# A change to a kernel

A Trainium2 kernel in Tile. Each change is traced through the code before it is run; then its result is given, and at the end why.

## The reference

~~~python
import jax, jax.numpy as jnp
from jax import lax
import numpy as np
D_MODEL = 1024
BATCH = 1
SEQ = 512
DEPTH = 2
CHUNK = 64
N_MIXERS = 2
N_A_LAYERS = (DEPTH + 1) // 2
N_B_LAYERS = DEPTH // 2
SGU_CHUNK = 2 * CHUNK
SGU_HALF = D_MODEL
SGU_GROUPS = 16
SGU_GROUP_DIM = SGU_HALF // SGU_GROUPS
RWKV_HEAD_DIM = 64
RWKV_HEADS = D_MODEL // RWKV_HEAD_DIM
DECAY_LORA = 64
AAA_LORA = 64
GATE_LORA = 160
GN_EPS = 64e-5
N_SHIFT_MIX = 6
FFN_DIM = 2816
CONV_WIDTH = 3
RMS_EPS = 1e-6
kernel_name = "hybrid_sgu_rwkv7_convffn_trunk"
def rms_norm(x, g):
    xf = x.astype(jnp.float32)
    y = xf * lax.rsqrt(jnp.mean(xf * xf, axis=-1, keepdims=True) + RMS_EPS)
    return (y * g.astype(jnp.float32)).astype(x.dtype)
def sgu_mixer(h, w_in, b_in, g_v, w_s, b_s, w_out):
    B, S, _ = h.shape
    z = jax.nn.gelu(h @ w_in + b_in, approximate=False)
    u, v = jnp.split(z, 2, axis=-1)
    v = rms_norm(v, g_v)
    n_blk = S // SGU_CHUNK
    v = v.reshape(B, n_blk, SGU_CHUNK, SGU_GROUPS, SGU_GROUP_DIM)
    causal = jnp.tril(jnp.ones((SGU_CHUNK, SGU_CHUNK), dtype=bool))
    w_causal = jnp.where(causal[None], w_s, 0)
    v = jnp.einsum('gts,bnsgc->bntgc', w_causal, v) + b_s.T[None, None, :, :, None]
    y = u * v.reshape(B, S, SGU_HALF)
    return y @ w_out
def token_shift(x):
    return jnp.pad(x, ((0, 0), (1, 0), (0, 0)))[:, :-1]
def wkv7_scan(r, w, k, v, a, b):
    B, S, H, N = r.shape
    def step(state, inp):
        r_t, w_t, k_t, v_t, a_t, b_t = inp
        sa = jnp.einsum('bhvk,bhk->bhv', state, a_t)
        state = (state * w_t[:, :, None, :]
                 + sa[..., None] * b_t[:, :, None, :]
                 + v_t[..., None] * k_t[:, :, None, :])
        y_t = jnp.einsum('bhvk,bhk->bhv', state, r_t)
        return state, y_t
    xs = tuple(jnp.swapaxes(t, 0, 1) for t in (r, w, k, v, a, b))
    s0 = jnp.zeros((B, H, N, N), jnp.float32)
    _, ys = lax.scan(step, s0, xs)
    return jnp.swapaxes(ys, 0, 1)
def rwkv7_mixer(h, mu, w_r, w_k, w_v, w_o, w0, w1, w2, a0, a1, a2,
                g1, g2, k_k, k_a, r_k, ln_w, ln_b):
    B, S, D = h.shape
    H, N = RWKV_HEADS, RWKV_HEAD_DIM
    f32 = jnp.float32
    xx = token_shift(h) - h
    xr = h + xx * mu[0]
    xw = h + xx * mu[1]
    xk = h + xx * mu[2]
    xv = h + xx * mu[3]
    xa = h + xx * mu[4]
    xg = h + xx * mu[5]
    r = xr @ w_r
    k = xk @ w_k
    v = xv @ w_v
    w = -jax.nn.softplus(-(w0 + jnp.tanh(xw @ w1) @ w2)) - 0.5
    a = jax.nn.sigmoid(a0 + (xa @ a1) @ a2)
    g = jax.nn.sigmoid(xg @ g1) @ g2
    def heads(t):
        return t.reshape(B, S, H, N).astype(f32)
    kk = heads(k * k_k)
    kk = kk * lax.rsqrt(jnp.maximum(jnp.sum(kk * kk, -1, keepdims=True), 1e-24))
    k = k * (1 + (a - 1) * k_a)
    r_h, k_h, v_h, a_h = heads(r), heads(k), heads(v), heads(a)
    decay = jnp.exp(-jnp.exp(heads(w)))
    y = wkv7_scan(r_h, decay, k_h, v_h, -kk, kk * a_h)
    mean = jnp.mean(y, -1, keepdims=True)
    var = jnp.mean(jnp.square(y - mean), -1, keepdims=True)
    y = ((y - mean) * lax.rsqrt(var + GN_EPS)).reshape(B, S, D)
    y = y * ln_w.astype(f32) + ln_b.astype(f32)
    bonus = jnp.sum(r_h * k_h * r_k.astype(f32), -1, keepdims=True) * v_h
    y = (y + bonus.reshape(B, S, D)).astype(h.dtype)
    return (y * g) @ w_o
def conv_ffn(h, w_up, conv_w, conv_b, w_down):
    S = h.shape[1]
    z = h @ w_up
    zp = jnp.pad(z, ((0, 0), (CONV_WIDTH - 1, 0), (0, 0)))
    z = sum(zp[:, j:j + S] * conv_w[j] for j in range(CONV_WIDTH)) + conv_b
    gate, val = jnp.split(z, 2, axis=-1)
    return (jax.nn.silu(gate) * val) @ w_down
def setup_inputs(seed: int = 0) -> dict:
    key = jax.random.key(seed)
    ks = iter(jax.random.split(key, 40))
    f32 = jnp.float32
    def nrm(shape, scale):
        return jax.random.normal(next(ks), shape, f32) * scale
    def gain(shape):
        return 1.0 + 0.05 * jax.random.normal(next(ks), shape, f32)
    D, NA, NB = D_MODEL, N_A_LAYERS, N_B_LAYERS
    H2, F2 = 2 * SGU_HALF, 2 * FFN_DIM
    return {
        "x": nrm((BATCH, SEQ, D), 1.0),
        "norm_mix_g": gain((DEPTH, D)),
        "norm_ffn_g": gain((DEPTH, D)),
        "norm_final_g": gain((D,)),
        "sgu_w_in": nrm((NA, D, H2), D ** -0.5),
        "sgu_b_in": nrm((NA, H2), 0.02),
        "sgu_g_v": gain((NA, SGU_HALF)),
        "sgu_w_s": nrm((NA, SGU_GROUPS, SGU_CHUNK, SGU_CHUNK), 0.5 * SGU_CHUNK ** -0.5),
        "sgu_b_s": gain((NA, SGU_GROUPS, SGU_CHUNK)),
        "sgu_w_out": nrm((NA, SGU_HALF, D), SGU_HALF ** -0.5),
        "rwkv_mu": jax.random.uniform(next(ks), (NB, N_SHIFT_MIX, D), f32),
        "rwkv_w_r": nrm((NB, D, D), D ** -0.5),
        "rwkv_w_k": nrm((NB, D, D), D ** -0.5),
        "rwkv_w_v": nrm((NB, D, D), D ** -0.5),
        "rwkv_w_o": nrm((NB, D, D), D ** -0.5),
        "rwkv_w0": jax.random.uniform(next(ks), (NB, D), f32, minval=-6.0, maxval=-1.0),
        "rwkv_w1": nrm((NB, D, DECAY_LORA), 0.1 * D ** -0.5),
        "rwkv_w2": nrm((NB, DECAY_LORA, D), 0.1 * DECAY_LORA ** -0.5),
        "rwkv_a0": nrm((NB, D), 0.1),
        "rwkv_a1": nrm((NB, D, AAA_LORA), 0.1 * D ** -0.5),
        "rwkv_a2": nrm((NB, AAA_LORA, D), 0.1 * AAA_LORA ** -0.5),
        "rwkv_g1": nrm((NB, D, GATE_LORA), D ** -0.5),
        "rwkv_g2": nrm((NB, GATE_LORA, D), GATE_LORA ** -0.5),
        "rwkv_k_k": 0.85 + 0.05 * jax.random.normal(next(ks), (NB, D), f32),
        "rwkv_k_a": gain((NB, D)),
        "rwkv_r_k": nrm((NB, RWKV_HEADS, RWKV_HEAD_DIM), 0.1),
        "rwkv_ln_w": gain((NB, D)),
        "rwkv_ln_b": nrm((NB, D), 0.02),
        "ffn_w_up": nrm((DEPTH, D, F2), D ** -0.5),
        "ffn_conv_w": nrm((DEPTH, CONV_WIDTH, F2), CONV_WIDTH ** -0.5),
        "ffn_conv_b": nrm((DEPTH, F2), 0.02),
        "ffn_w_down": nrm((DEPTH, FFN_DIM, D), FFN_DIM ** -0.5),
    }
def reference(x, norm_mix_g, norm_ffn_g, norm_final_g,
              sgu_w_in, sgu_b_in, sgu_g_v, sgu_w_s, sgu_b_s, sgu_w_out,
              rwkv_mu, rwkv_w_r, rwkv_w_k, rwkv_w_v, rwkv_w_o,
              rwkv_w0, rwkv_w1, rwkv_w2, rwkv_a0, rwkv_a1, rwkv_a2,
              rwkv_g1, rwkv_g2, rwkv_k_k, rwkv_k_a, rwkv_r_k, rwkv_ln_w, rwkv_ln_b,
              ffn_w_up, ffn_conv_w, ffn_conv_b, ffn_w_down):
    h = x
    for i in range(DEPTH):
        hn = rms_norm(h, norm_mix_g[i])
        j = i // N_MIXERS
        if i % N_MIXERS == 0:
            h = h + sgu_mixer(hn, sgu_w_in[j], sgu_b_in[j], sgu_g_v[j],
                              sgu_w_s[j], sgu_b_s[j], sgu_w_out[j])
        else:
            h = h + rwkv7_mixer(hn, rwkv_mu[j], rwkv_w_r[j], rwkv_w_k[j], rwkv_w_v[j], rwkv_w_o[j],
                                rwkv_w0[j], rwkv_w1[j], rwkv_w2[j],
                                rwkv_a0[j], rwkv_a1[j], rwkv_a2[j],
                                rwkv_g1[j], rwkv_g2[j], rwkv_k_k[j], rwkv_k_a[j], rwkv_r_k[j],
                                rwkv_ln_w[j], rwkv_ln_b[j])
        h = h + conv_ffn(rms_norm(h, norm_ffn_g[i]), ffn_w_up[i], ffn_conv_w[i],
                         ffn_conv_b[i], ffn_w_down[i])
    return rms_norm(h, norm_final_g)
_drawn_inputs = setup_inputs
def setup_inputs(seed=0):
    import zlib
    import numpy as np
    out = dict(_drawn_inputs(seed))
    spreads = {}
    factors = {'sgu_b_in': 3.023,
     'sgu_g_v': 4.26,
     'rwkv_w1': 8.0,
     'rwkv_w2': 8.0,
     'rwkv_a0': 3.486,
     'rwkv_a1': 8.0,
     'rwkv_a2': 8.0,
     'rwkv_ln_w': 2.834,
     'rwkv_ln_b': 8.0,
     'ffn_conv_b': 2.958}
    for name, (base, spread) in spreads.items():
        noise = np.random.default_rng([zlib.crc32(name.encode()), seed]).standard_normal(out[name].shape)
        drawn = base * np.exp(spread * noise) if base else spread * noise
        out[name] = __import__('jax').numpy.asarray(drawn.astype(out[name].dtype))
    for name, factor in factors.items():
        out[name] = (out[name] * factor).astype(out[name].dtype)
    return out
~~~

## The kernel

This version passes the check below. Parts that the changes do not touch are left out, as marked.

~~~python
import math
from contextlib import ExitStack
import numpy as np
import concourse.bacc as bacc
import concourse.bass as bass
import concourse.tile as tile
from concourse import mybir
from concourse.bass_utils import run_bass_kernel_spmd
F32 = mybir.dt.float32
F32R = mybir.dt.float32r
AF = mybir.ActivationFunctionType
ALU = mybir.AluOpType
AX = mybir.AxisListType
PSUM = bass.MemoryType.PSUM
DRAM = bass.MemoryType.DRAM
P = 128
D = 1024
KT = 8
T = 512
NF = 22
C = 64
NCH = T // C
RMS_EPS = 1e-6
GN_EPS = 64e-5
C1 = -0.5 * math.exp(-0.5)
RATES = ((1.0, 6), (1.2, 6, 0.5), (1, 1, 0.8))
BANKS = dict(mm=3, aux=3, e=1, us=1)
PARAMS = [
    ("norm_mix_g", 16), ("norm_ffn_g", 16), ("norm_final_g", 8), ("b_u", 8), ("mu", 48),
    ("w0", 8), ("a0", 8), ("k_k", 8), ("k_a", 8), ("r_k", 8), ("ln_w", 8), ("ln_b", 8),
    ("conv_w", 264), ("conv_b", 88),
]
POFF, _o = {}, 0
for _n, _c in PARAMS:
    POFF[_n] = _o
    _o += _c
NPAR = _o
COFF = dict(ident=0, bones=128, center=256, masks=384, smask=512, causal=768, blk2=896, one=898)
NCST = 899
def constants():
    c = np.zeros((P, NCST), np.float32)
    i = np.arange(P)
    same = (i[:, None] // C) == (i[None, :] // C)
    c[:, 0:128] = np.eye(P)
    c[:, 128:256] = same
    c[:, 256:384] = np.eye(P) - same / C
    s, t = (i % C)[:, None], np.arange(C)[None, :]
    c[:, 384:448] = s < t
    c[:, 448:512] = s <= t
    c[:, 512:768] = (np.arange(256) % C != 0)[None, :]
    c[:, 768:896] = i[:, None] <= i[None, :]
    c[:, 896:898] = (i[:, None] // C) == np.arange(2)[None, :]
    c[:, 898] = 1.0
    return c
def layout(inp):
    f = {k: np.asarray(v) for k, v in inp.items()}
    def cols(a):
        return a.reshape(-1, P).T
    def tile_m(w):
        k, m = w.shape
        return w.reshape(k // P, P, m // P, P).transpose(2, 1, 0, 3).reshape(m // P, P, (k // P) * P)
    def tile_k(w):
        n = w.shape[1] // 512
        return w.reshape(4, 2, P, n, 512).transpose(3, 0, 2, 1, 4).reshape(n, 4, P, 1024)
    a = {}
    a["xT"] = f["x"][0].T.reshape(KT, P, T)
# ... lines 67 to 79 left out
    a["wk"] = tile_m(f["rwkv_w_k"][0])
    a["wo"] = tile_m(f["rwkv_w_o"][0])
    l1 = [f[n][0].reshape(KT, P, 64).transpose(1, 0, 2) for n in ("rwkv_w1", "rwkv_a1")]
    g1 = f["rwkv_g1"][0].reshape(KT, P, 160).transpose(1, 0, 2)
# ... lines 84 to 95 left out
    a["cst"] = constants()
    return {k: np.ascontiguousarray(v) for k, v in a.items()}
class Emit:
    def __init__(self, ctx, tc, A, out):
        self.tc, self.nc, self.A, self.out = tc, tc.nc, A, out
        nc = tc.nc
        self.gp = gp = ctx.enter_context(tc.tile_pool(name="gp", bufs=1))
        self.wp = ctx.enter_context(tc.tile_pool(name="wp", bufs=2))
        self.xr = ctx.enter_context(tc.tile_pool(name="xring", bufs=1))
        self.cst = gp.tile([P, NCST], F32, name="cst")
        self.par = gp.tile([P, NPAR], F32, name="par")
        self.hz = [gp.tile([P, T + 1], F32, name=f"h{k}") for k in range(KT)]
# ... lines 108 to 114 left out
        self.ps = ctx.enter_context(tc.tile_pool(name="ps", bufs=1, space=PSUM))
        self.n = self.turn = 0
        self.x = []
    def c(self, name, w, rows=slice(0, P)):
        return self.cst[rows, COFF[name]:COFF[name] + w]
    def p(self, name, j):
        o = POFF[name] + j
        return self.par[:, o:o + 1]
    def uid(self, s):
        self.n += 1
        return f"{s}_{self.n}"
    def acc(self, tag=None):
        if tag is None:
            self.turn = 1 - self.turn
            tag = ("mm", "aux")[self.turn]
        return self.ps.tile([P, T], F32, tag=tag, bufs=BANKS[tag], name=self.uid(tag))
    def dense_steps(self, acc, w, xs, c0=0, step=2):
        for k in range(0, len(xs), step):
            self.dense(acc, w, xs[k:k + step], first=k == 0, last=k + step >= len(xs), c0=c0 + k * P)
            yield
    def split(self, pool, src, shape, tag, bufs=None, scale=None, rows=None, lo_eng=None):
        nc = self.nc
        hi = pool.tile(shape, F32R, tag=tag + "h", bufs=bufs, name=self.uid(tag + "h"))
        lo = pool.tile(shape, F32R, tag=tag + "l", bufs=bufs, name=self.uid(tag + "l"))
        r = slice(0, P) if rows is None else slice(0, rows)
        n = src.shape[-1]
        if scale is None:
            nc.scalar.copy(hi[r, :n], src)
            (lo_eng or nc.vector).tensor_tensor(lo[r, :n], src, hi[r, :n].bitcast(F32), ALU.subtract)
        else:
            nc.scalar.activation(hi[r, :n], src, AF.Copy, scale=scale)
            nc.vector.scalar_tensor_tensor(lo[r, :n], src, scale, hi[r, :n].bitcast(F32), ALU.mult, ALU.subtract)
        return hi, lo
    def weights(self, src, n=1024, rows=P, part=512):
        w = self.wp.tile([P, 1024], F32, tag="w32", bufs=2, name=self.uid("w32"))
        self.nc.sync.dma_start(w[:rows, :n], src)
        return part, [self.split(self.wp, w[:rows, c:min(c + part, n)], [P, 512], "w", bufs=3, rows=rows)
                      for c in range(0, n, part)]
    @staticmethod
    def wcols(w, c, n, rows=slice(None)):
        part, t = w
        i, o = divmod(c, part)
        return t[i][0][rows, o:o + n], t[i][1][rows, o:o + n]
    def mm3(self, acc, w, x, first, last):
        mm = self.nc.tensor.matmul
        (wh, wl), (xh, xl) = w, x
        mm(acc, wh, xh, start=first, stop=False)
        mm(acc, wh, xl, start=False, stop=False)
        mm(acc, wl, xh, start=False, stop=last)
    def dense(self, acc, w, xs, ncol=P, first=True, last=True, c0=0):
        for k, x in enumerate(xs):
            self.mm3(acc, self.wcols(w, c0 + k * ncol, ncol), x, first and k == 0, last and k == len(xs) - 1)
    def operand(self, src, scale=None, lo_eng=None):
        return self.split(self.xr, src, [P, T], "mx", bufs=10, scale=scale, lo_eng=lo_eng)
    def absorb(self, k, gain):
        nc = self.nc
        if k == 0:
            self.x = []
        if gain is not None:
            self.x.append(self.operand(self.h[k], scale=self.p(*gain[:1], gain[1] + k)))
        if k == 0:
            self.ss = self.gp.tile([P, T], F32, tag="ss", bufs=1, name=self.uid("ss"))
            nc.scalar.activation(self.ss, self.h[k], AF.Square)
        else:
            sq = self.gp.tile([P, T], F32, tag="sq", bufs=2, name=self.uid("sq"))
            nc.scalar.activation(sq, self.h[k], AF.Square)
            (nc.vector if k == KT - 1 else nc.gpsimd).tensor_tensor(self.ss, self.ss, sq, ALU.add)
    def rstd(self):
# ... lines 183 to 186 left out
        r = self.gp.tile([P, 4], F32, tag="rt", bufs=1, name=self.uid("rt"))
# ... lines 188 to 192 left out
        rb = self.gp.tile([P, T], F32, tag="rb", bufs=1, name=self.uid("rb"))
        nc.scalar.copy(rb, z)
        return r, rb
    def rsqrt(self, pool, out, src, scale, eps):
        nc = self.nc
        n = src.shape[-1]
        m = pool.tile([P, n], F32, tag=f"rs{n}", bufs=2, name=self.uid("rs"))
        nc.vector.tensor_scalar(m, src, scale, eps, ALU.mult, ALU.add)
        nc.gpsimd.tensor_tensor(out, m, self.mhalf.to_broadcast([P, n]), ALU.pow)
    def sgu(self, gain):
        nc, tc, A = self.nc, self.tc, self.A
        with ExitStack() as ctx:
            sp = ctx.enter_context(tc.tile_pool(name="sgu", bufs=1))
            x = self.x
            r, rb = self.rstd()
            bvg = sp.tile([P, 2, D], F32, name="bvg")
            nc.sync.dma_start(bvg, A["bvg"].unsqueeze(0).to_broadcast([P, 2, D]))
            bs = sp.tile([P, KT, P], F32, name="bs")
# ... lines 211 to 213 left out
            ws = sp.tile([P, 16, P], F32, name="ws")
# ... lines 215 to 218 left out
            vt = [sp.tile([P, D], F32, name=f"vt{b}") for b in range(4)]
            ssv = sp.tile([P, 2, 4], F32, name="ssv")
            junk = sp.tile([P, 512], F32, name="junk")
# ... lines 222 to 236 left out
            sv = sp.tile([P, 4], F32, name="sv")
            rv = sp.tile([P, 4], F32, name="rv")
# ... lines 239 to 243 left out
            for m in range(KT):
# ... lines 245 to 247 left out
                u = sp.tile([P, T], F32, tag="u", bufs=3, name=self.uid("u"))
# ... lines 249 to 256 left out
                t = sp.tile([P, T], F32, tag="sg", bufs=2, name=self.uid("sg"))
# ... lines 258 to 267 left out
    def ffn(self, l, gain):
        nc, tc, A = self.nc, self.tc, self.A
        with ExitStack() as ctx:
            fp = ctx.enter_context(tc.tile_pool(name=f"ffn{l}", bufs=1))
            x = self.x
            _, rb = self.rstd()
            zs = [fp.tile([P, T + 2], F32, name=f"z{i}") for i in range(4)]
# ... lines 275 to 278 left out
            def cw(j, i):
                return self.p("conv_w", (l * 3 + j) * 44 + i)
            for j in range(NF):
                cv = []
                for i in (j, NF + j):
# ... lines 284 to 289 left out
                    c = fp.tile([P, T], F32, tag="cv", bufs=4, name=self.uid("cv"))
# ... lines 291 to 304 left out
    def final(self, gain):
        nc, tc = self.nc, self.tc
        with ExitStack() as ctx:
            fp = ctx.enter_context(tc.tile_pool(name="fin", bufs=1))
            _, rb = self.rstd()
            for k in range(KT):
                o = fp.tile([P, T], F32, tag="o", bufs=3, name=self.uid("o"))
                nc.vector.scalar_tensor_tensor(o, self.h[k], self.p("norm_final_g", k), rb, ALU.mult, ALU.mult)
                nc.sync.dma_start(self.out[k], o)
    def dump(self, gain):
        for k in range(KT):
            self.nc.sync.dma_start(self.out[k], self.h[k])
    def rwkv(self, gain):
        nc, tc, A = self.nc, self.tc, self.A
        V, S, G = nc.vector, nc.scalar, nc.gpsimd
        with ExitStack() as ctx:
            r = self.r = type("Rwkv", (), {})()
            dp = r.dp = ctx.enter_context(tc.tile_pool(name="rdram", bufs=1, space=DRAM))
            r.hd = [dp.tile([P, T], F32, name=f"hd{p}") for p in range(KT)]
            r.gd = [dp.tile([4, P, T], F32, name=f"gd{g}") for g in range(2)]
            r.std = dp.tile([NCH, P, KT, 2, P], F32, name="std")
            r.lpd = dp.tile([NCH, 2, KT, C, P], F32, name="lpd")
            r.btd = dp.tile([NCH, P, KT, 2, C], F32, name="btd")
            r.vtd = dp.tile([NCH, P, KT, C], F32, name="vtd")
            rp = ctx.enter_context(tc.tile_pool(name="rw", bufs=1))
            dpar = rp.tile([P, 6, KT], F32, name="dpar")
            omu = rp.tile([P, 48], F32, name="omu")
            r.gc = rp.tile([P, KT, NCH], F32, name="gc")
            r.rt = [rp.tile([P, 4, T], F32, name=f"rt{g}") for g in range(2)]
            def pr(name):
                return self.par[:, POFF[name]:POFF[name] + KT]
# ... lines 336 to 343 left out
            xp = ctx.enter_context(tc.tile_pool(name="mix", bufs=1))
            r.lr = [xp.tile([P, T], F32R, name="lrh"), xp.tile([P, T], F32R, name="lrl")]
            def mix(i, k):
                j = i * KT + k
                t = xp.tile([P, T], F32, tag="mt", bufs=2, name=self.uid("mt"))
                S.activation(t, self.hz[k][:, 0:T], AF.Copy, scale=self.p("mu", j))
                V.scalar_tensor_tensor(t, self.h[k], omu[:, j:j + 1], t, ALU.mult, ALU.add)
                return self.operand(t, lo_eng=G)
            r.mix = mix
            with ExitStack() as actx:
                self.rwkv_first(r, omu, actx.enter_context(tc.tile_pool(name="first", bufs=1)))
            self.rwkv_main(r, ctx, gain)
    def rwkv_first(self, r, omu, ep):
        nc, A = self.nc, self.A
        V, S, G = nc.vector, nc.scalar, nc.gpsimd
# ... lines 359 to 361 left out
        def tmp(tag, bufs, w=T):
            return ep.tile([P, w], F32, tag=tag, bufs=bufs, name=self.uid(tag))
        def lowrank(src, n, scales, rows=P):
            w32 = self.wp.tile([P, 1024], F32, tag="w32", bufs=2, name=self.uid("w32"))
            nc.sync.dma_start(w32[:, 0:KT * n], src)
            wk = w32[:, 0:KT * n].rearrange("p (k j c) -> p k j c", k=KT, j=len(scales))
            for j, sc in enumerate(scales):
                V.tensor_tensor(wk[:, :, j], wk[:, :, j], sc.unsqueeze(2).to_broadcast([P, KT, n // len(scales)]), ALU.mult)
            w = 512, [self.split(self.wp, w32[:, c:c + 512], [P, 512], "w", bufs=3) for c in range(0, KT * n, 512)]
            a = self.acc()
            self.dense(a[0:n], w, hx, ncol=n)
            return a[0:n]
        lw = [lowrank(A["l1"], P, [f[:, :, 1], f[:, :, 4]]) for f in (om, mu)]
        _, rb = self.rstd()
        def shifted(now, before, n):
            t, u = tmp("lt", 2), tmp("lu", 2, T + 1)
            G.memset(u[:, 0:1], 0.0)
            V.tensor_tensor(t[0:n], now, rb[0:n], ALU.mult)
            V.tensor_tensor(u[0:n, 1:], before, rb[0:n], ALU.mult)
            G.tensor_tensor(t[0:n], t[0:n], u[0:n, 0:T], ALU.add)
            return t
# ... lines 383 to 422 left out
    def rwkv_main(self, r, ctx, gain):
        nc, tc, A = self.nc, self.tc, self.A
        V, S, G = nc.vector, nc.scalar, nc.gpsimd
        h0, h1 = slice(0, 64), slice(64, 128)
        H = (h0, h1)
        std, lpd, btd, vtd, rt, gc, dq = r.std, r.lpd, r.btd, r.vtd, r.rt, r.gc, r.dq
        U = 4
        W2 = U * C
        ip = ctx.enter_context(tc.tile_pool(name="invert", bufs=1))
        ctx = ctx.enter_context(ExitStack())
        ep = ctx.enter_context(tc.tile_pool(name="pairs", bufs=1))
        def tile_(shape, tag, bufs):
            return ep.tile(shape, F32, tag=tag, bufs=bufs, name=self.uid(tag))
        def tmp(tag, bufs, w=W2):
            return tile_([P, w], tag, bufs)
        def c3(t):
            return t.rearrange("p (c t) -> p c t", t=C)
        def bc(t, n):
            return t.unsqueeze(2).to_broadcast([t.shape[0], t.shape[1], n])
        ks, xk, xv, done, vdone = {}, [], [], set(), set()
        l2 = [ep.tile([P, D], F32R, name=f"l2{t}") for t in "hl"]
        w32 = self.wp.tile([P, 1024], F32, tag="w32", bufs=2, name=self.uid("w32"))
# ... lines 445 to 449 left out
        def keys():
            xk.extend(r.mix(2, k) for k in range(KT))
            for m in range(KT):
                w = self.weights(A["wk"][m])
                a = self.acc("mm")
                yield from self.dense_steps(a, w, xk)
                ks[m] = tmp("key", KT, T)
                S.copy(ks[m], a)
                yield
        def values():
            for j in range(2):
                xv.extend(r.mix(3, k) for k in range(4 * j, 4 * j + 4))
                yield
            for m in range(KT):
                g, i = divmod(m, 4)
                w = self.weights(A["wv"][m])
                a = self.acc("mm")
                yield from self.dense_steps(a, w, xv)
                v = tmp("v", 2, T)
                S.copy(v, a)
                vt = tile_([P, NCH, C], "vt", 2)
                q = self.acc("mm")
                for b in range(4):
                    nc.tensor.matmul(q[:, b * P:(b + 1) * P], v[:, b * P:(b + 1) * P], self.c("center", P),
                                     start=True, stop=True)
                q4 = q.rearrange("p (b h f) -> p b h f", b=4, h=2)
                for hd in range(2):
                    for par in range(2):
                        S.copy(vt[H[1 - hd], par::2, :], q4[H[par], :, hd, :])
                nc.sync.dma_start(vtd[:, :, m].rearrange("c p f -> p c f"), vt)
                while m not in done:
                    yield
                q = self.acc("mm")
                nc.tensor.matmul(q, self.c("bones", P), rt[g][:, i, :], start=True, stop=True)
                b = rt[g][:, i, :]
                V.tensor_tensor(b, q, v, ALU.mult)
                S.activation(b, b, AF.Identity, bias=self.p("ln_b", m))
                vdone.add(m)
                yield
        def decay(p, hf, u):
            cols, ch = slice(hf * W2, (hf + 1) * W2), slice(hf * U, (hf + 1) * U)
            k = ks[p][:, cols]
            th, u.ta = tmp("t1", 3), tmp("t1", 3)
            for j, x in enumerate((th, u.ta)):
                a = self.acc(("e", "us")[j])
                self.mm3(a[:, 0:W2], [t[H[j], p * P:(p + 1) * P] for t in l2], [t[H[j], cols] for t in r.lr], True, True)
                S.activation(x, a[:, 0:W2], AF.Tanh, scale=0.5, bias=dq(j, p))
            u.kn = tmp("t4", 4)
            S.activation(u.kn, k, AF.Copy, scale=dq(2, p))
            V.tensor_scalar(th, th, 1.0, None, ALU.add)
            yield
            cum = tmp("t2", 2)
            V.tensor_tensor_scan(cum, self.c("smask", W2), th, 0.0, ALU.mult, ALU.add)
            u.gt = tile_([P, U, C + 1], "gt", 2)
            G.memset(u.gt[:, :, 0:1], 1.0)
            S.activation(u.gt[:, :, 1:], c3(cum), AF.Exp, scale=C1)
            u.ei = tmp("t3", 2)
            S.activation(u.ei, cum, AF.Exp, scale=-C1)
            V.tensor_copy(gc[:, p, ch], u.gt[:, :, C])
            yield
            sq = tmp("t2", 2)
            S.activation(sq, u.kn, AF.Square)
            q = self.acc("aux")
            for b in range(U // 2):
                nc.tensor.matmul(q[:, 2 * b:2 * b + 2], sq[:, b * P:(b + 1) * P], self.c("blk2", 2),
                                 start=True, stop=True)
            u.n2 = tile_([P, 2, U], "n2", 2)
            G.memset(u.n2, 1.0)
            for hd in range(2):
                for par in range(2):
                    V.tensor_scalar(u.n2[H[hd], hd, par::2], q[H[par], hd:U:2], 1e-24, None, ALU.max)
            V.reciprocal(u.n2, u.n2)
            yield
        def pair(p, hf, u):
            g, i = divmod(p, 4)
            cols, ch = slice(hf * W2, (hf + 1) * W2), slice(hf * U, (hf + 1) * U)
            k, rr = ks[p][:, cols], rt[g][:, i, cols]
            gt, ei, kn, n2 = u.gt, u.ei, u.kn, u.n2
            ar = tile_([P, U, 2, C], "ar", 2)
            G.tensor_tensor(ar[:, :, 0, :], c3(kn), gt[:, :, 0:C], ALU.mult)
            G.tensor_tensor(ar[:, :, 1, :], c3(rr), gt[:, :, 1:], ALU.mult)
            for hd in range(2):
                nc.sync.dma_start(std[ch, H[hd], p, hd, :].rearrange("c p t -> p c t"),
                                  ar[H[hd]].rearrange("p c a t -> p c (a t)"))
            kp = tmp("t4", 4)
            V.tensor_scalar(kp, u.ta, dq(4, p), dq(5, p), ALU.mult, ALU.add)
            G.tensor_tensor(kp, kp, k, ALU.mult)
            bk = tile_([P, U, 3, C], "bk", 2)
            V.scalar_tensor_tensor(u.ta, u.ta, 1.0, ei, ALU.add, ALU.mult)
            V.scalar_tensor_tensor(bk[:, :, 0, :], c3(kn), -0.5, c3(u.ta), ALU.mult, ALU.mult)
            S.copy(bk[:, :, 2, :], bk[:, :, 0, :])
            G.tensor_tensor(bk[:, :, 1, :], c3(kp), c3(ei), ALU.mult)
            V.scalar_tensor_tensor(rr, rr, self.p("r_k", p), kp, ALU.mult, ALU.mult)
            yield
            masks = self.c("masks", P)
            for hd in range(2):
                def bkc(c):
                    return bk[H[hd], c, hd:hd + 2, :].rearrange("p a t -> p (a t)")
                q = self.acc("aux").rearrange("p (c t) -> p c t", t=P)
                for c in range(U):
                    nc.tensor.matmul(q[:, c, :], bkc(c), ar[H[hd], c].rearrange("p a t -> p (a t)"), start=True, stop=True)
                lq = tile_([P, U, P], "lq", 3)
                for c in range(U):
                    V.scalar_tensor_tensor(lq[:, c, :], q[:, c, :], n2[:, hd, c:c + 1], masks, ALU.mult, ALU.mult)
                nc.sync.dma_start(lpd[ch, hd, p].rearrange("c s t -> s c t"), lq[H[hd]])
                nc.sync.dma_start(std[ch, H[1 - hd], p, hd, :].rearrange("c p t -> p c t"), lq[H[1 - hd]])
                yield
            be = tile_([P, U, 3, C], "bk", 2)
            G.tensor_tensor(be.rearrange("p c a t -> p c (a t)"), bk.rearrange("p c a t -> p c (a t)"),
                            bc(gc[:, p, ch], 3 * C), ALU.mult)
            bt = tile_([P, U, 2, C], "bt", 2)
            q = self.acc("aux").rearrange("p (h c t) -> p h c t", h=2, t=C)
            for hd in range(2):
                for c in range(U):
                    nc.tensor.transpose(q[:, hd, c, :], be[H[hd], c, hd:hd + 2, :].rearrange("p a t -> p (a t)"),
                                        self.c("ident", P)[H[hd], H[hd]])
                V.tensor_tensor(bt[:, :, hd, :], q[:, hd], bc(n2[:, hd, :], C), ALU.mult)
            nc.sync.dma_start(btd[ch, :, p].rearrange("c p a t -> p c (a t)"), bt.rearrange("p c a t -> p c (a t)"))
            yield
        def pairs(hf):
            def start(p):
                while p not in ks:
                    next(kg)
                units[p] = type("Unit", (), {})()
                return decay(p, hf, units[p])
            units = {}
            yield from start(0)
            for p in range(KT):
                nxt = start(p + 1) if p + 1 < KT else iter(())
                for _ in pair(p, hf, units[p]):
                    next(nxt, None)
                    yield
                yield from nxt
                if hf == 1:
                    done.add(p)
        def invert(hf):
            ld = lpd[hf * U:(hf + 1) * U].rearrange("c h p s t -> (c h p) s t")
            tn_d = r.dp.tile([64, 32, 32], F32, name=self.uid("tnd"))
            li, tt = ip.tile([P, 32, 32], F32, tag="li", bufs=1, name=self.uid("li")), ip.tile([P, 32, 32], F32, tag="tt", bufs=1, name=self.uid("tt"))
            pr = ip.tile([P, 272], F32, tag="pr", bufs=1, name=self.uid("pr"))
            G.memset(tt, 0.0)
            G.memset(tt.rearrange("p s t -> p (s t)")[:, 0:1024:33], 1.0)
            B = (slice(0, 32), slice(32, 64))
            for b in range(2):
                nc.sync.dma_start(li[H[b]], ld[:, B[b], B[b]])
            yield
            for j in range(31):
                ni, nj = 31 - j, j + 1
                a = li[:, j, j + 1:32].unsqueeze(1).to_broadcast([P, nj, ni])
                b = tt[:, 0:nj, j].unsqueeze(2).to_broadcast([P, nj, ni])
                q = pr[:, 0:ni * nj].rearrange("p (c i) -> p c i", i=ni)
                V.tensor_tensor(q, a, b, ALU.mult)
                V.tensor_tensor(tt[:, 0:nj, j + 1:32], tt[:, 0:nj, j + 1:32], q, ALU.add)
                if j % 4 == 3:
                    yield
            tn = li[h0]
            S.copy(tn, tt[h0].rearrange("p s t -> p t s"))
            nc.sync.dma_start(tn_d, tn)
            for b in range(2):
                nc.sync.dma_start(ld[:, B[b], B[b]], tt[H[b]])
            yield
            m1, m2 = ip.tile([P, 2, 16, 32], F32, tag="m1", bufs=1, name=self.uid("m1")), ip.tile([P, 2, 16, 32], F32, tag="m2", bufs=1, name=self.uid("m2"))
            for q in range(4):
                rows, un = slice(32 * q, 32 * q + 32), slice(16 * q, 16 * q + 16)
                nc.sync.dma_start(m1[rows, 0], ld[un, B[0], B[1]].rearrange("u s t -> s u t"))
                nc.sync.dma_start(m1[rows, 1], tn_d[un].rearrange("u s t -> s u t"))
                nc.sync.dma_start(m2[rows, 0], ld[un, B[1], B[1]].rearrange("u s t -> s u t"))
            yield
            for a, x, y, o in ((m1, m1[:, 0], m1[:, 1], m2[:, 1]), (m2, m2[:, 1], m2[:, 0], m1[:, 0])):
                ps = self.acc("aux").rearrange("p (u t) -> p u t", t=32)
                for u in range(16):
                    for q in range(4):
                        rows = slice(32 * q, 32 * q + 32)
                        nc.tensor.matmul(ps[rows, u, :], x[rows, u, :], y[rows, u, :], start=True, stop=True,
                                         tile_position=(32 * q, 32 * q))
                S.copy(o, ps)
                yield
            for q in range(4):
                rows, un = slice(32 * q, 32 * q + 32), slice(16 * q, 16 * q + 16)
                nc.sync.dma_start(ld[un, B[0], B[1]].rearrange("u s t -> s u t"), m1[rows, 0])
            yield
        chunks, outs = {}, {}
        def load(c):
            st, pt = tile_([P, KT, 2, P], "st", 2), tile_([P, KT, P], "pt", 2)
            bt, vu = tile_([P, KT, 2, C], "cbt", 2), tile_([P, KT, 2, C], "vu", 2)
            nc.sync.dma_start(st, std[c])
            for hd in range(2):
                nc.sync.dma_start(vu[H[1 - hd], :, hd, :], vtd[c, H[1 - hd]])
                nc.sync.dma_start(pt[H[hd]], lpd[c, hd].rearrange("p s t -> s p t"))
                if c == 0:
                    G.memset(vu[H[hd], :, hd, :], 0.0)
            nc.sync.dma_start(bt, btd[c])
            chunks[c] = st, pt, bt, vu
        def scan(g):
            ps = slice(4 * g, 4 * g + 4)
            ih = [(i, 4 * g + i, hd) for i in range(4) for hd in range(2)]
            y = None
            for c in range(NCH):
                last = c == NCH - 1
                if g == 0:
                    if c == 0:
                        load(0)
                    if not last:
                        load(c + 1)
                st, pt, bt, vu = chunks[c]
                if c % 2 == 0:
                    y = tile_([P, 4, 2, C], "y", 4)
                us = self.acc(("us", "mm")[g]).rearrange("p (a i f) -> p a i f", a=2, i=4)
                e = self.acc(("e", "mm")[g]).rearrange("p (a i f) -> p a i f", a=2, i=4)
                for i, p, hd in ih:
                    nc.tensor.matmul(us[H[hd], 0, i, :], st[:, p, hd, 0:C], vu[:, p, hd, :], start=True, stop=True)
                wt = tile_([P, 4, C], "wt", 4)
                V.tensor_copy(wt, us[:, 0])
                if not last:
                    s0 = tile_([P, 4, C], "wt", 4)
                    for hd in range(2):
                        G.tensor_tensor(s0[H[hd]], vu[H[hd], ps, hd, :], bc(gc[H[hd], ps, c], C), ALU.mult)
                yield
                for n, (i, p, hd) in enumerate(ih):
                    nc.tensor.matmul(e[H[hd], 0, i, :], st[:, p, hd, C:P], vu[:, p, hd, :],
                                     start=i == 0, stop=False, skip_group_check=True)
                for i, p, hd in ih:
                    nc.tensor.matmul(us[H[hd], 1, i, :], pt[H[hd], p, 0:C], wt[H[hd], i, :], start=True, stop=True)
                V.tensor_copy(vu[h0, ps, 0, :], us[h0, 1])
                S.copy(vu[h1, ps, 1, :], us[h1, 1])
                yield
                if not last:
                    for i, p, hd in ih:
                        nc.tensor.matmul(us[H[hd], 0, i, :], bt[:, p, hd, :], vu[:, p, hd, :], start=True, stop=True)
                    nvu = chunks[c + 1][3]
                    for hd in range(2):
                        V.tensor_tensor(nvu[H[hd], ps, hd, :], us[H[hd], 0], s0[H[hd]], ALU.add)
                for i, p, hd in ih:
                    nc.tensor.matmul(e[H[hd], 0, i, :], pt[H[hd], p, C:P], vu[H[hd], p, hd, :],
                                     start=False, stop=True, skip_group_check=True)
                for hd in range(2):
                    S.copy(y[H[c % 2], :, hd, :], e[H[hd], 0])
                yield
                if c % 2 == 1:
                    yield from finish(g, c // 2, y)
        def finish(g, b, y):
            y3 = y.rearrange("p i h f -> p (i h) f")
            gb = tile_([P, 4, P], "gb", 2)
            ts = slice(b * P, (b + 1) * P)
            nc.sync.dma_start(gb, r.gd[g][:, :, ts].rearrange("i p t -> p i t"))
            sq = tile_([P, 2 * 4, C], "ysq", 1)
            S.activation(sq, y3, AF.Square)
            ss, rs = tmp("gs", 2, 8), tmp("gr", 2, 8)
            V.tensor_reduce(ss, sq, AX.X, ALU.add)
            self.rsqrt(ep, rs, ss, 1.0 / C, GN_EPS)
            V.tensor_tensor(y3, y3, bc(rs, C), ALU.mult)
            yield
            q = self.acc("aux")
            for i in range(4):
                nc.tensor.transpose(q[:, i * P:(i + 1) * P], y[:, i].rearrange("p h f -> p (h f)"), self.c("ident", P))
            for i in range(4):
                o = rt[g][:, i, ts]
                V.scalar_tensor_tensor(o, q[:, i * P:(i + 1) * P], self.p("ln_w", 4 * g + i), o, ALU.mult, ALU.add)
            G.tensor_tensor(rt[g][:, :, ts], rt[g][:, :, ts], gb, ALU.mult)
            for i in range(4):
                p = 4 * g + i
                if b == 0:
                    outs[p] = [self.xr.tile([P, T], F32R, tag=t, bufs=10, name=self.uid(t)) for t in ("mxh", "mxl")]
                oh, ol = outs[p]
                S.copy(oh[:, ts], rt[g][:, i, ts])
                V.tensor_tensor(ol[:, ts], rt[g][:, i, ts], oh[:, ts].bitcast(F32), ALU.subtract)
            yield
        def chain(*gs):
            for x in gs:
                yield from x
        def lockstep(a, b):
            for _ in a:
                yield
                next(b, None)
                yield
            yield from b
        kg = keys()
        fill = chain(kg, values())
        self.weave(pairs(0), None, fill, *RATES[0])
        self.weave(pairs(1), invert(0), fill, *RATES[1])
        while KT - 1 not in vdone:
            next(fill)
        ctx.close()
        ep = ctx.enter_context(tc.tile_pool(name="scan", bufs=1))
        for k in range(KT):
            nc.sync.dma_start(self.h[k], r.hd[k])
        self.weave(lockstep(scan(0), scan(1)), invert(1), fill, *RATES[2])
        for m in range(KT):
            w = self.weights(A["wo"][m])
            a = self.acc()
            self.dense(a, w, [outs[p] for p in range(KT)])
            V.tensor_tensor(self.h[m], self.h[m], a, ALU.add)
            self.absorb(m, gain)
        ctx.close()
    def weave(self, main, side, fill, rate, lag, side_rate=0.5):
        tc, nc = self.tc, self.nc
        marks, due, side_due = [], 0.0, 0.0
        n0 = len(nc.cur_bb.bb.instructions)
        for _ in main:
            new = nc.cur_bb.bb.instructions[n0:]
            pe = [i for i in new if i.engine == mybir.EngineType.PE]
            marks.extend(pe[-1:] or marks[-1:])
            due += rate
            side_due += side_rate if side else 0
            while side_due >= 1:
                side_due -= 1
                next(side, None)
            while due >= 1:
                due -= 1
                if len(marks) > lag:
                    with tc.issue_after(marks[-1 - lag]):
                        next(fill, None)
                else:
                    next(fill, None)
            n0 = len(nc.cur_bb.bb.instructions)
        for _ in side or ():
            pass
def emit(tc, A, out, phases=("sgu", "ffn0", "rwkv", "ffn1", "final")):
    with ExitStack() as ctx:
        e = Emit(ctx, tc, A, out)
        e.mhalf = e.gp.tile([P, 1], F32, name="mhalf")
        tc.nc.gpsimd.memset(e.mhalf, -0.5)
        gains = dict(sgu=("norm_mix_g", 0), ffn0=("norm_ffn_g", 0), rwkv=("norm_mix_g", KT), ffn1=("norm_ffn_g", KT))
        for k in range(KT):
            e.absorb(k, gains.get(phases[0]))
        for i, ph in enumerate(phases):
            gain = gains.get(phases[i + 1]) if i + 1 < len(phases) else None
            if ph.startswith("ffn"):
                e.ffn(int(ph[3:]), gain)
            else:
                getattr(e, ph)(gain)
def kernel(**inputs):
    arrays = layout(inputs)
    nc = bacc.Bacc("TRN2", target_bir_lowering=False, num_devices=1)
    A = {k: nc.dram_tensor(f"in_{k}", v.shape, mybir.dt.from_np(v.dtype), kind="ExternalInput").ap()
         for k, v in arrays.items()}
    out = nc.dram_tensor("out_yT", (KT, P, T), F32, kind="ExternalOutput").ap()
    with tile.TileContext(nc) as tc:
        emit(tc, A, out)
    r = run_bass_kernel_spmd(nc, [{f"in_{k}": v for k, v in arrays.items()}], core_ids=[0])
    y = np.asarray(r.results[0]["out_yT"])
    return np.ascontiguousarray(y.reshape(D, T).T)[None]
~~~

## The check

Each version is built for the chip and then run in the instruction-level simulator with its race detector on. The run must end, and the outputs must be finite and agree with the reference within bounds. A version can fail by a data race, a semaphore race, a deadlock, NaN or inf, wrong values, a read of memory that it has not written, or a refusal by the build. The simulator fills memory that was never written with NaN and refuses most reads of bytes that still belong to an earlier tile. Tile gives a tile its slot at its first write; tiles of one tag take their slots in the order in which the code first writes them, while other ready work may be reordered; a deadlock over slots is found when the kernel is built. The race detector takes semaphore waits and drains, with what follows from them, as order. Queue order serves between TensorE's matmuls and transposes, except in the row-tile case below; on another engine it does not order a compute instruction's write after an earlier compute instruction's read, whatever the distance. It also counts as data races, when nothing orders them, two engines on one PSUM bank and 32-partition quadrant, reads included; two matmuls from different row tiles of one tiling mode into one bank and quadrant; and two Pool instructions in which different Q7 cores both read or both write the same 16 partitions, the cores being counted from each operand's start partition. A wait on an engine's compute instruction covers its earlier compute instructions. Most reads of SBUF or PSUM bytes last written under another tensor's name are refused, padding included.

## Change 1, to the kernel above

~~~diff
--- before.py
+++ after.py
@@ -23,7 +23,9 @@
 RMS_EPS = 1e-6
 GN_EPS = 64e-5
 C1 = -0.5 * math.exp(-0.5)
-RATES = ((1.0, 6), (1.2, 6, 0.5), (1, 1, 0.8))
+RATES = ((1.0, 6), (1.2, 6, 0.5), (1.5, 2, 1.0), (1, 1), (1.0, 2))
+LAG = 4
+VB = 8
 BANKS = dict(mm=3, aux=3, e=1, us=1)
 PARAMS = [
     ("norm_mix_g", 16), ("norm_ffn_g", 16), ("norm_final_g", 8), ("b_u", 8), ("mu", 48),
@@ -629,74 +631,79 @@
                 nc.sync.dma_start(ld[un, B[0], B[1]].rearrange("u s t -> s u t"), m1[rows, 0])
             yield
         chunks, outs = {}, {}
-        def load(c):
-            st, pt = tile_([P, KT, 2, P], "st", 2), tile_([P, KT, P], "pt", 2)
-            bt, vu = tile_([P, KT, 2, C], "cbt", 2), tile_([P, KT, 2, C], "vu", 2)
-            nc.sync.dma_start(st, std[c])
+        def load(g, c):
+            ps = slice(4 * g, 4 * g + 4)
+            st, pt = tile_([P, 4, 2, P], "st", 4), tile_([P, 4, P], "pt", 4)
+            bt, vu = tile_([P, 4, 2, C], "cbt", 4), tile_([P, 4, 2, C], "vu", 4)
+            nc.sync.dma_start(st, std[c][:, ps])
             for hd in range(2):
-                nc.sync.dma_start(vu[H[1 - hd], :, hd, :], vtd[c, H[1 - hd]])
-                nc.sync.dma_start(pt[H[hd]], lpd[c, hd].rearrange("p s t -> s p t"))
+                nc.sync.dma_start(vu[H[1 - hd], :, hd, :], vtd[c, H[1 - hd], ps])
+                nc.sync.dma_start(pt[H[hd]], lpd[c, hd, ps].rearrange("p s t -> s p t"))
                 if c == 0:
                     G.memset(vu[H[hd], :, hd, :], 0.0)
-            nc.sync.dma_start(bt, btd[c])
-            chunks[c] = st, pt, bt, vu
+            nc.sync.dma_start(bt, btd[c][:, ps])
+            chunks[g, c] = st, pt, bt, vu
         def scan(g):
-            ps = slice(4 * g, 4 * g + 4)
-            ih = [(i, 4 * g + i, hd) for i in range(4) for hd in range(2)]
-            y = None
+            ih = [(i, hd) for hd in range(2) for i in range(4)]
+            y, late = None, iter(())
             for c in range(NCH):
                 last = c == NCH - 1
-                if g == 0:
-                    if c == 0:
-                        load(0)
-                    if not last:
-                        load(c + 1)
-                st, pt, bt, vu = chunks[c]
+                if c == 0:
+                    load(g, 0)
+                if not last:
+                    load(g, c + 1)
+                st, pt, bt, vu = chunks.pop((g, c))
                 if c % 2 == 0:
                     y = tile_([P, 4, 2, C], "y", 4)
                 us = self.acc(("us", "mm")[g]).rearrange("p (a i f) -> p a i f", a=2, i=4)
                 e = self.acc(("e", "mm")[g]).rearrange("p (a i f) -> p a i f", a=2, i=4)
-                for i, p, hd in ih:
-                    nc.tensor.matmul(us[H[hd], 0, i, :], st[:, p, hd, 0:C], vu[:, p, hd, :], start=True, stop=True)
+                for i, hd in ih:
+                    nc.tensor.matmul(us[H[hd], 0, i, :], st[:, i, hd, 0:C], vu[:, i, hd, :], start=True, stop=True)
                 wt = tile_([P, 4, C], "wt", 4)
                 V.tensor_copy(wt, us[:, 0])
                 if not last:
                     s0 = tile_([P, 4, C], "wt", 4)
                     for hd in range(2):
-                        G.tensor_tensor(s0[H[hd]], vu[H[hd], ps, hd, :], bc(gc[H[hd], ps, c], C), ALU.mult)
-                yield
-                for n, (i, p, hd) in enumerate(ih):
-                    nc.tensor.matmul(e[H[hd], 0, i, :], st[:, p, hd, C:P], vu[:, p, hd, :],
+                        G.tensor_tensor(s0[H[hd]], vu[H[hd], :, hd, :], bc(gc[H[hd], 4 * g:4 * g + 4, c], C), ALU.mult)
+                next(late, None)
+                yield
+                for i, hd in ih:
+                    nc.tensor.matmul(us[H[hd], 1, i, :], pt[H[hd], i, 0:C], wt[H[hd], i, :], start=True, stop=True)
+                V.tensor_copy(vu[h0, :, 0, :], us[h0, 1])
+                S.copy(vu[h1, :, 1, :], us[h1, 1])
+                for i, hd in ih:
+                    nc.tensor.matmul(e[H[hd], 0, i, :], st[:, i, hd, C:P], vu[:, i, hd, :],
                                      start=i == 0, stop=False, skip_group_check=True)
-                for i, p, hd in ih:
-                    nc.tensor.matmul(us[H[hd], 1, i, :], pt[H[hd], p, 0:C], wt[H[hd], i, :], start=True, stop=True)
-                V.tensor_copy(vu[h0, ps, 0, :], us[h0, 1])
-                S.copy(vu[h1, ps, 1, :], us[h1, 1])
+                next(late, None)
                 yield
                 if not last:
-                    for i, p, hd in ih:
-                        nc.tensor.matmul(us[H[hd], 0, i, :], bt[:, p, hd, :], vu[:, p, hd, :], start=True, stop=True)
-                    nvu = chunks[c + 1][3]
+                    for i, hd in ih:
+                        nc.tensor.matmul(us[H[hd], 0, i, :], bt[:, i, hd, :], vu[:, i, hd, :], start=True, stop=True)
+                    nvu = chunks[g, c + 1][3]
                     for hd in range(2):
-                        V.tensor_tensor(nvu[H[hd], ps, hd, :], us[H[hd], 0], s0[H[hd]], ALU.add)
-                for i, p, hd in ih:
-                    nc.tensor.matmul(e[H[hd], 0, i, :], pt[H[hd], p, C:P], vu[H[hd], p, hd, :],
+                        V.tensor_tensor(nvu[H[hd], :, hd, :], us[H[hd], 0], s0[H[hd]], ALU.add)
+                for i, hd in ih:
+                    nc.tensor.matmul(e[H[hd], 0, i, :], pt[H[hd], i, C:P], vu[H[hd], i, hd, :],
                                      start=False, stop=True, skip_group_check=True)
                 for hd in range(2):
                     S.copy(y[H[c % 2], :, hd, :], e[H[hd], 0])
+                next(late, None)
                 yield
                 if c % 2 == 1:
-                    yield from finish(g, c // 2, y)
+                    late = finish(g, c // 2, y)
+            yield from late
         def finish(g, b, y):
             y3 = y.rearrange("p i h f -> p (i h) f")
             gb = tile_([P, 4, P], "gb", 2)
             ts = slice(b * P, (b + 1) * P)
             nc.sync.dma_start(gb, r.gd[g][:, :, ts].rearrange("i p t -> p i t"))
-            sq = tile_([P, 2 * 4, C], "ysq", 1)
+            sq = tile_([P, 2 * 4, C], "ysq", 2)
             S.activation(sq, y3, AF.Square)
+            yield
             ss, rs = tmp("gs", 2, 8), tmp("gr", 2, 8)
             V.tensor_reduce(ss, sq, AX.X, ALU.add)
             self.rsqrt(ep, rs, ss, 1.0 / C, GN_EPS)
+            yield
             V.tensor_tensor(y3, y3, bc(rs, C), ALU.mult)
             yield
             q = self.acc("aux")
@@ -717,29 +724,55 @@
         def chain(*gs):
             for x in gs:
                 yield from x
-        def lockstep(a, b):
-            for _ in a:
+        def project(g):
+            for m in range(KT):
+                w = self.weights(A["wo"][m][:, 512 * g:512 * g + 512], n=512)
+                a = self.acc("mm")
+                yield from self.dense_steps(a, w, [outs[4 * g + i] for i in range(4)])
+                V.tensor_tensor(self.h[m], self.h[m], a, ALU.add)
+                if g == 1:
+                    self.absorb(m, gain)
+        def take(gen, n):
+            for _ in range(n):
+                if next(gen, self) is self:
+                    return
+                yield
+        def lockstep(a, b, n):
+            for _ in range(n):
+                next(a, None)
                 yield
                 next(b, None)
                 yield
-            yield from b
         kg = keys()
         fill = chain(kg, values())
         self.weave(pairs(0), None, fill, *RATES[0])
-        self.weave(pairs(1), invert(0), fill, *RATES[1])
-        while KT - 1 not in vdone:
+        inv = invert(0)
+        self.weave(pairs(1), inv, fill, *RATES[1])
+        for _ in inv:
+            pass
+        while VB - 1 not in vdone:
             next(fill)
-        ctx.close()
-        ep = ctx.enter_context(tc.tile_pool(name="scan", bufs=1))
+        if VB == KT:
+            ctx.close()
+            ep = ctx.enter_context(tc.tile_pool(name="scan", bufs=1))
+        s0, s1, inv = scan(0), scan(1), invert(1)
+        n = 3 * LAG
+        self.weave(take(s0, n), inv, fill, *RATES[2])
+        for _ in inv:
+            pass
+        for _ in fill:
+            pass
         for k in range(KT):
             nc.sync.dma_start(self.h[k], r.hd[k])
-        self.weave(lockstep(scan(0), scan(1)), invert(1), fill, *RATES[2])
-        for m in range(KT):
-            w = self.weights(A["wo"][m])
-            a = self.acc()
-            self.dense(a, w, [outs[p] for p in range(KT)])
-            V.tensor_tensor(self.h[m], self.h[m], a, ALU.add)
-            self.absorb(m, gain)
+        self.weave(lockstep(s0, s1, 3 * (NCH - LAG) + 4), None, iter(()), *RATES[3])
+        for _ in s0:
+            pass
+        p0 = project(0)
+        self.weave(s1, None, p0, *RATES[4])
+        for _ in p0:
+            pass
+        for _ in project(1):
+            pass
         ctx.close()
     def weave(self, main, side, fill, rate, lag, side_rate=0.5):
         tc, nc = self.tc, self.nc
@@ -762,8 +795,6 @@
                 else:
                     next(fill, None)
             n0 = len(nc.cur_bb.bb.instructions)
-        for _ in side or ():
-            pass
 def emit(tc, A, out, phases=("sgu", "ffn0", "rwkv", "ffn1", "final")):
     with ExitStack() as ctx:
         e = Emit(ctx, tc, A, out)
~~~

### Trace

1. The diff, in order.
 - `RATES` gains entries; `LAG = 4` and `VB = 8` are new.
 - `load(g, c)` makes half-width tiles (4 heads pairs) with 4 slots per tag in place of 2 full-width ones. It reads `std[c][:, ps]`, `vtd[c, H[1 - hd], ps]`, `lpd[c, hd, ps]` and `btd[c][:, ps]`, and stores under `chunks[g, c]`.
 - `scan` makes `ih` hd-major, indexes by `i`, pops its chunk, and drives `finish` through `late`. The block of `st[..., C:P]` matmuls into `e` moves below the `pt` solve and the two copies into `vu`.
 - `finish` has two more yields, and `ysq` has 2 slots.
 - `project`, `take` and a bounded `lockstep` are new. The drive runs `scan(0)` ahead by 12 steps, then both, then `scan(1)` with `project(0)`, then `project(1)`.
 - `weave` no longer drains `side`.

2. Constants. `RATES[2]` is `(1.5, 2, 1.0)` for rate, lag and side_rate; entries 3 and 4 give rate and lag only, with the default side rate. The calls match `weave(main, side, fill, rate, lag, side_rate=0.5)`. `VB == KT` holds, so `ctx.close()` and the `scan` pool run as earlier.

3. Loads. `st` is [P,4,2,P] from `std[c][:, ps]`, which is [P,4,2,P]. `vu[H[1 - hd], :, hd, :]` is [64,4,64], as is `vtd[c, H[1 - hd], ps]`. `lpd[c, hd, ps]` is [4,64,128], rearranged to [64,4,128] for `pt[H[hd]]`. `bt` matches. At c = 0 the `vu[H[hd]]` halves get zeros; at later chunks `nvu` supplies them. Every byte has a writer under its own name.

4. Slots of the chunk tags. Each scan holds chunk c and c + 1, so two scans hold 4 of 4. When `scan(0)` reaches c = 4 and loads 5, chunk 3's last reads already stand earlier in the code; `scan(1)` then loads 0 and 1. At no allocation do five tiles have reads still to come in code order. `wt`: `wt` and `s0` per scan, 4 of 4, with both last reads in the third step. No cycle here.

5. Does the `late` finish end before it is replaced? It is set after chunk 1's third yield. Chunk 2 gives three `next` calls (square; sums and power; multiply), chunk 3's first call runs transposes and outputs. It is replaced only after chunk 3's third yield. Thus `y` has at most 2 live per scan, 4 slots; `gb` one per scan, 2 slots; `ysq`, `gs` and `gr` likewise. The last `late` is consumed by `yield from late`.

6. Now the moved `e` block. What does `vu` hold? For hd = 0, rows h0 hold the carried state, from `V.tensor_tensor(nvu[H[hd], :, hd, :], us[H[hd], 0], s0[H[hd]], ALU.add)`, and rows h1 hold v from `vtd`. What does `st` hold? From `pair`, `std[ch, H[hd], p, hd, :]` receives `ar`, whose columns 0:C are the kk part and C:P the r part; the other rows receive `lq`. So `st[:, i, hd, C:P]` against `vu[:, i, hd, :]` computes r times the state plus the masked r-k term times v.
 Is the state still there at that point? The new order is:
 `nc.tensor.matmul(us[H[hd], 1, i, :], pt[H[hd], i, 0:C], wt[H[hd], i, :], ...)`
 `V.tensor_copy(vu[h0, :, 0, :], us[h0, 1])`
 `S.copy(vu[h1, :, 1, :], us[h1, 1])`
 then the `e` matmuls reading `vu[:, i, hd, :]`.
 The two copies cover exactly the state halves: h0 with hd 0, h1 with hd 1. In the earlier text the `e` block came before these copies.

7. Could scheduling restore the old order? Dependencies are traced in code order, so these matmuls become readers after the writes, and the waits hold them until the copies land. They read the solved vectors u in place of the state S on every schedule. The earlier text recorded the opposite relation, write after read.

8. Run it. At c = 0, S = 0, so the right contribution of those rows is zero, while the new one is r times u, with u from `pt` times `wt`; `wt` includes the lq part times v, which is not zero. At c = 4 the term r·S is absent and r·u stands instead. At c = 7 the same. The following `pt[H[hd], i, C:P]` times `vu[H[hd], i, hd, :]` into `e` correctly uses u, so it does not cancel the error.
 The state update `bt` times `vu` still uses [u, v] and `s0` was taken from `vu` earlier, so the state itself stays right; only y is wrong, in all 8 chunks and all 16 heads. Everything remains finite.

9. Does normalisation hide it? `finish` divides y by its own spread, then `V.scalar_tensor_tensor(o, q..., self.p("ln_w", ...), o, ...)` scales by a `ln_w` near 2.8. A wrong direction is normalised to unit size and carried through `wo` into h. It cannot fall within a sensible bound.

10. The bank of `e`. hd-major order starts with (0,0), which clears quadrants 0 and 1, then i = 1..3 overwrite; (0,1) clears quadrants 2 and 3. The PSUM page of the Trainium skill states that clearing works per bank and quadrants written, so the groups are independent. The `pt` row tiles hd land in quadrants of the same hd only, hence no two row tiles of one tiling mode meet in a quadrant.

11. `mm` with 3 banks. `scan(1)` holds `us` and `e`, `project(0)` or `values` one accumulator: three live at most, since a new accumulator comes after its predecessor's evacuation. `finish` uses `aux`. No slot cycle is visible.

12. The drive. `take` spends 12 steps of `s0`; 12 chunk steps plus 4 finish steps remain, which `lockstep` covers with n = 16. `s0` is drained before `project(0)`, so `outs[0..3]` exist and are full. `for _ in fill` ends before h is reloaded from `hd`; after `vdone` holds 7 the rest of `fill` is one bare yield. `invert(0)` is drained explicitly before the `scan` pool opens, and `invert(1)` after `s0` did chunks 0 to 3, which read only `lpd[0:4]` plus `load(0, 4)` at c = 4.
 When is that load written? `take` makes twelve calls; the twelfth returns at chunk 3's third yield, so c = 4's body has not begun. But `load(g, c + 1)` at c = 3 loads chunk 4, inside the tenth call.

13. Is `lpd[4]` then read too early? `invert(1)` rewrites `ld` for chunks 4 to 7. It yields once after its loads, 7 times in the 31-trip loop (j = 3, 7, ..., 27), once after the stores, once after the m1/m2 loads, twice in the multiply loop and once at the end: 13 yields. At side rate 1.0, `next(side)` follows each main step, so by the tenth main call only 9 side steps have run. The final stores of `ld[un, B[0], B[1]]`, in the thirteenth, come after `load(0, 4)` in code. So group 0's chunk 4 `pt` takes un-inverted blocks: ordered by tracking, hence wrong data, not a race. That is a second, finite fault of value.

14. Space. The scan pool totals st 16, pt 8, cbt 8, vu 8, wt 4, y 8, gb 4, ysq 4 KiB plus little, near 60 KiB. The growth is 2 KiB in `ysq`, and the closed `pairs` pool held `key` 16, `l2` 8 and some 40 more. It fits.

15. `project` slices `wo` to 512 columns, four k-blocks of 128, matching `outs[4 * g + i]` and `c0=k * P`. `mx` slots: 8 outs, then 8 absorbed operands over 10; the dense of later m does not depend on those operands, so it may go ahead and free slots.

16. Weighing. Nothing printed points to a refusal, race or hang. The certain fault is the `e` block reading `vu` after its state half is replaced, with the early load of chunk 4 beside it. The forecast is that the run will end with finite outputs that disagree with the reference.

Verdict before the run: it gives wrong values (chance of passing: 3 in 100).

### Result

The version gave wrong values.

~~~text
output 0 (1, 512, 1024): relative error 8.955e-01 (under 2e-2 is asked for); farthest at (0, 141, 857): -2.1891849040985107 for 2.638639211654663
~~~

## Trying a fix

Steps 6 and 13 found both faults. The relative error 8.955e-01 fits `e` using u for the state; token 141 lies in chunk 2, before chunk 4's early load could matter. Restore state reads before the copies; place all thirteen inversion steps before the tenth scan call.

~~~diff
--- before.py
+++ after.py
@@ -24,5 +24,5 @@
 GN_EPS = 64e-5
 C1 = -0.5 * math.exp(-0.5)
-RATES = ((1.0, 6), (1.2, 6, 0.5), (1.5, 2, 1.0), (1, 1), (1.0, 2))
+RATES = ((1.0, 6), (1.2, 6, 0.5), (1.5, 2, 1.5), (1, 1), (1.0, 2))
 LAG = 4
 VB = 8
@@ -670,9 +670,9 @@
                 for i, hd in ih:
                     nc.tensor.matmul(us[H[hd], 1, i, :], pt[H[hd], i, 0:C], wt[H[hd], i, :], start=True, stop=True)
-                V.tensor_copy(vu[h0, :, 0, :], us[h0, 1])
-                S.copy(vu[h1, :, 1, :], us[h1, 1])
                 for i, hd in ih:
                     nc.tensor.matmul(e[H[hd], 0, i, :], st[:, i, hd, C:P], vu[:, i, hd, :],
                                      start=i == 0, stop=False, skip_group_check=True)
+                V.tensor_copy(vu[h0, :, 0, :], us[h0, 1])
+                S.copy(vu[h1, :, 1, :], us[h1, 1])
                 next(late, None)
                 yield
~~~

The `e` block stays behind the solve but reads the state before either copy, which now waits for that read. Nine main calls at side rate 1.5 give 13 inversion steps, so the final stores precede `load(0, 4)`. No tile or slot is added. The margin is half a step, and the sooner inversion shifts `aux` use; a further hidden value fault is the remaining risk, but none shows in the printed drive. Chance of passing: 88 in 100.

The patched version passed the check.

The run confirms that the patched version meets the check; it was not run on a chip. The patch cures both value faults. The solve still precedes the `e` block, but the copies into `vu` wait for that block's reads again, as in the first kernel, where in change 1 the block waited for the copies, and `invert(1)` is spread over fewer scan steps. Draining `inv` before the tenth call would also serve. Neither hunk was run alone, so the rate hunk is not separately proven.

## Why change 1 failed

Tile keeps a read and a write of the same bytes in the order in which the code writes them, so a read moved below an overwrite gets the new value, with no race to report. The early load obeys the same rule: the old `lockstep` put 22 main steps, at 0.8 hence 17 side steps, before chunk 4's load. A chip would be harmed too: the program itself computes other values.

The trace in hindsight. The forecast was right, decided by steps 6 to 8. Step 13 found the early load, but "takes un-inverted blocks" is too wide: the ninth side step already stored the inverted diagonal blocks, and only the `B[0], B[1]` block was stale. Step 8's "the state itself stays right" is therefore false for group 0 from chunk 4's update on, whose u is wrong. Step 12's "`load(0, 4)` at c = 4" is false: it runs at c = 3, as the second paragraph of step 12 itself corrects. Step 4's "both last reads in the third step" is false for `wt`, last read by the `pt` matmuls of the second step. The counts recomputed hold: 13 yields, tenth call, n = 16, 60 KiB. The first run already settled that the build accepts space and slots; the patched version adds none.

To carry over. When a reordering moves a read past an in-place overwrite, check which value the operand holds at the new place. When a prefetch runs beside a generator that rewrites its source, count both generators' steps up to the load.
